# Decoder layers with sparse, stick-breaking and forgetting attention, expert lookup, gated feed-forward

A Trainium2 kernel in raw Bass, and a series of changes to it. Each change is traced through the code, then its result is given.

One program runs a chain of attention and feed-forward stages over 512 tokens and 16 meta columns, with one instruction stream for each engine. The PE streams weight tiles from a four-slot ring and writes PSUM banks, the scalar engine evaluates table functions, the vector engine does norms, masks, selection and residual sums, and the pool engine builds constants, gates diagonals and issues indirect gathers. Engines are ordered by `Signal` semaphores that start with a credit of 4, so `ready(n)` waits for item n and `free(n, depth)` waits until a buffer of that depth may be reused. Within one engine, `Steps` counts the instructions passed to it on an own semaphore, and `steps.wait()` waits until all of them so far have completed. In the expert stage the vector engine picks 16 experts for each head while the pool engine gathers the rows of experts picked before.

## The inputs

The reference program's inputs, by name, type and shape:

~~~text
x: float32 [1, 512, 1024]
c: float32 [1, 1024]
w_ada: float32 [1, 1024, 6144]
b_ada: float32 [1, 6144]
norm1_g: float32 [1, 1024]
norm2_g: float32 [1, 1024]
w_in: float32 [1, 1024, 5704]
rel_bias: float32 [32, 8]
w_proj_a: float32 [1, 512, 1024]
w_proj_b: float32 [1, 512, 1024]
w_out: float32 [1, 1024, 1024]
peer_wq: float32 [1, 1024, 2048]
peer_sub_keys: float32 [1, 8, 2, 128, 128]
peer_u: float32 [1, 16384, 1024]
peer_v: float32 [1, 16384, 1024]
final_g: float32 [1024]
meta_tokens_2: float32 [16, 1024]
norm1_w_2: float32 [1, 1024]
w_in_2: float32 [1, 1024, 2056]
b_fgate_2: float32 [1, 8]
q_norm_w_2: float32 [1, 64]
k_norm_w_2: float32 [1, 64]
w_pool_2: float32 [1, 4, 128, 128]
pool_scale_2: float32 [1, 512]
w_out_2: float32 [1, 1024, 1024]
norm2_w_2: float32 [1, 1024]
w_gate_2: float32 [1, 1024, 2816]
w_up_2: float32 [1, 1024, 2816]
w_down_2: float32 [1, 2816, 1024]
~~~

## The kernel

This version passes the check below. Parts that the changes do not touch are left out, as marked.

~~~python
import concourse.bass as bass
from concourse import mybir
from contextlib import ExitStack, contextmanager
P = 128
D = 1024
KT = D // P
T = 512
TT = T // P
META = 16
L2 = META + T
NH, DH = 8, 64
HP = NH // 2
TOPK = 128
BUCKETS = 32
REL = T + P - 1
PH, NK, PK = 8, 128, 16
ADA = 6 * D // P
FF = 2816 // P
EPS = 1e-6
GATED, TAKEN = -1e30, -3e38
SLOTS = 4
G, GS = 2, 4
GROUPS = PK // G
IDX_SCALE = 64 ** -0.5 * 8 ** -0.5
B_ADA, G1, G2, GF, N1, N2, QN, PS, BF = 0, 48, 56, 64, 72, 80, 88, 90, 94
SMALL = 96
S_QK, S_KI, S_WI, S_V, S_GATE = 0, 20, 21, 22, 30
S_PROJ, S_OUT, S_WQ = 46, 54, 62
S_IN2, S_V2, S_FG, S_POOL, S_OUT2, S_UP, S_DOWN = 78, 90, 94, 95, 96, 104, 148
TILES = 172
SQ0, MS = [0, 8, 16, 24, 40], [0, 1, 2, 3, 12]
class Signal:
    CREDIT = 4
    def __init__(self, sem):
        self.sem = sem
    def ready(self, n):
        return n + 1 + self.CREDIT
    def free(self, n, depth):
        return n + 1 + self.CREDIT - depth
class Steps:
    def __init__(self, eng, sem):
        self.eng, self.sem, self.n, self.shift = eng, sem, 0, 0
    def __call__(self, instruction):
        instruction.then_inc(self.sem, 1)
        self.n += 1
    def wait(self):
        self.eng.wait_ge(self.sem, self.shift + self.n)
    @contextmanager
    def loop(self, count, per):
        with self.eng.Fori(0, count) as i:
            base, shift = self.n, self.shift
            self.shift = shift + i * per
            yield i
            assert self.n - base == per, (self.n - base, per)
        self.n, self.shift = base + per * count, shift
def program(nc, xT, metaT, cond, w_ada, small, onehot, rel_bias, w_stream, sub_keys, experts, outT):
    f32, u32 = mybir.dt.float32, mybir.dt.uint32
    ALU, ACT, AX = mybir.AluOpType, mybir.ActivationFunctionType, mybir.AxisListType.X
    rel_dram = nc.dram_tensor("rel_rows", (NH, REL + 1), f32, kind="Internal").ap()
    ctx = ExitStack()
    with ctx:
        def sb(name, shape, dtype=f32):
            return ctx.enter_context(nc.sbuf_tensor(name, shape, dtype))
        def sem(name):
            return ctx.enter_context(nc.semaphore(name))
# ... lines 66 to 83 left out
        ARENA = 36300
        arena = sb("arena", [P, ARENA])
        used = [0]
        def take(*shape):
            n = 1
            for s in shape:
                n *= s
            a = arena[:, used[0]:used[0] + n]
            used[0] += n
            assert used[0] <= ARENA, used[0]
            if len(shape) == 2:
                a = a.rearrange("p (a b) -> p a b", b=shape[1])
            if len(shape) == 3:
                a = a.rearrange("p (a b c) -> p a b c", b=shape[1], c=shape[2])
            return a
        qk = take(20, T)
        QI, KA, QA, KB, QB = 0, 4, 8, 12, 16
# ... lines 101 to 174 left out
        psum = ctx.enter_context(nc.psum_tensor("psum", [P, 8 * 512], f32))
        def bank(b, width=512, start=0):
            return psum[:, b * 512 + start:b * 512 + start + width]
        def seam(b, width=L2):
            return psum[:, (b + 1) * 512 - META:(b + 1) * 512 - META + width]
        zs_all = [bank(2), bank(3, 384), bank(4, 256), bank(3, 128, 384)]
        us_all = [bank(5), bank(7), bank(5), bank(7)]
        ring_ready = [sem(f"ring_ready{i}") for i in range(SLOTS)]
        x_loaded, vec_loaded, meta_loaded, cond_loaded = (sem(n) for n in (
# ... lines 184 to 189 left out
        consts_done = sem("consts_done")
        signals = {"pe": [], "act": [], "dve": [], "pool": []}
        def signal(engine, name):
            s = Signal(sem(name))
            signals[engine].append(s)
            return s
# ... lines 196 to 211 left out
        score_done = signal("dve", "score_done")
        score_gated = signal("pool", "score_gated")
        staged = signal("dve", "staged")
        s_done = signal("pe", "s_done")
        s_taken = signal("dve", "s_taken")
        exp_done = signal("act", "exp_done")
        p_done = signal("dve", "p_done")
        t_done = signal("pe", "t_done")
        t_taken = signal("act", "t_taken")
        pv_done = signal("pe", "pv_done")
        y_taken = signal("dve", "y_taken")
        z_done = signal("pe", "z_done")
        soft_done = signal("act", "soft_done")
        sp_done = signal("dve", "sp_done")
        sp_gated = signal("pool", "sp_gated")
        u_done = signal("pe", "u_done")
        half_zeroed = signal("pool", "half_zeroed")
        a_done = signal("act", "a_done")
        yb_done = signal("pe", "yb_done")
        yb_taken = signal("dve", "yb_taken")
        key_done = signal("pe", "key_done")
        key_taken = signal("act", "key_taken")
        htok_done = signal("pe", "htok_done")
        htok_taken = signal("act", "htok_taken")
        idx_ready = signal("dve", "idx_ready")
        eslot_done = signal("pool", "eslot_done")
        best_done = signal("dve", "best_done")
        best_exp = signal("act", "best_exp")
        pre_done = signal("dve", "pre_done")
        gelu_done = signal("act", "gelu_done")
        rows_used = signal("dve", "rows_used")
        acc_done = signal("dve", "acc_done")
        f_done = signal("pe", "f_done")
        f_taken = signal("dve", "f_taken")
# ... lines 246 to 253 left out
        o_ready = signal("dve", "o_ready")
        cum_pick = [ident[0:NH, h:h + 1].to_broadcast([NH, P]) for h in range(NH)]
        own = {e: sem(f"{e}_step") for e in ("act", "dve", "pool")}
        held = {e: sem(f"{e}_held") for e in ("act", "dve", "pool", "pe")}
        def start(eng, name):
            for s in signals[name]:
                eng.sem_inc(s.sem, Signal.CREDIT)
        def tell(eng, steps, s):
            steps.wait()
            eng.sem_inc(s.sem, 1)
        block = ctx.enter_context(nc.Block())
        @block.sync
        def _(sp_eng):
            eng = sp_eng
# ... lines 268 to 282 left out
        def _(pe):
            mm = nc.tensor.matmul
            start(pe, "pe")
            def tile(t0, j, q=0, per=0):
                n = t0 + j
                pe.wait_ge(ring_ready[n % SLOTS], 16 * (n // SLOTS + 1) + q * (16 * per // SLOTS))
                return ring[:, n % SLOTS, :].rearrange("p (k m) -> p k m", m=P)
            def norm(c, with_meta):
                for k in range(KT):
                    pe.wait_ge(sq_ready.sem, sq_ready.ready(SQ0[c] + k))
                    if k == 0 and c:
                        pe.wait_ge(ms_ready.sem, ms_ready.ready(MS[c] - 1))
                    if with_meta:
                        mm(seam(2, META), ones[:], sq[:, k % 2, 0:META], start=k == 0, stop=k == KT - 1)
                    mm(bank(3), ones[:], sq[:, k % 2, META:], start=k == 0, stop=k == KT - 1)\
                        .then_inc(sq_used.sem, 1)
            def dense(out, w, rhs):
                for k in range(w.shape[1]):
                    last = mm(out, w[:, k, :], rhs[:, k, :], start=k == 0, stop=k == w.shape[1] - 1)
                return last
# ... lines 303 to 326 left out
            with pe.Fori(0, 2) as q:
                for j in range(4):
                    w = tile(S_V, j, q, 4)
                    pe.wait_ge(dense_dve.sem, dense_dve.free(22 + q * 4 + j, 2))
                    for i in range(TT):
                        for k in range(KT):
                            last = mm(bank(j % 2, P, i * P), hn[:, k, META + i * P:META + (i + 1) * P],
                                      w[:, k, :], start=k == 0, stop=k == KT - 1)
                    last.then_inc(tile_done.sem, 1)
# ... lines 336 to 342 left out
            for i in range(1, TT):
                for h in range(NH):
                    pe.wait_ge(relu_done.sem, relu_done.free(n, 2))
                    r = slice(64 * (h % 2), 64 * (h % 2) + 64)
                    mm(bank(4 + n % 2, P * (i + 1)), qk[r, QI + h // 2, i * P:(i + 1) * P],
                       ki[r, 0:P * (i + 1)], start=True, stop=True).then_inc(idx_done.sem, 1)
                    n += 1
            units = [(e, i) for e in range(2) for i in range(TT)]
            U = len(units)
            pe.wait_ge(relu_done.sem, relu_done.ready(23))
            with pe.Fori(0, HP) as q:
                pe.wait_ge(staged.sem, staged.ready(q))
                for u in range(U + 1):
                    if u < U:
                        e, i = units[u]
                        r = slice(64 * e, 64 * e + 64)
                        pe.wait_ge(s_taken.sem, s_taken.free(q * U + u, 2))
                        mm(bank(2 + u % 2, P * (i + 1)), stage[0][r, i * P:(i + 1) * P],
                           stage[1][r, 0:P * (i + 1)], start=True, stop=True).then_inc(s_done.sem, 1)
                    if u >= 1:
# ... lines 363 to 366 left out
                        for j in range(i + 1):
                            last = nc.tensor.transpose(bank(4 + w % 2, P, j * P),
                                                       logit[w % 2][:, j * P:(j + 1) * P], ident[:])
                        last.then_inc(t_done.sem, 1)
                        if w == 0:
                            pe.wait_ge(y_taken.sem, y_taken.free(q, 1))
                        pe.wait_ge(t_taken.sem, t_taken.ready(q * U + w))
                        for j in range(i + 1):
                            last = mm(bank(6, P, i * P)[64 * e:64 * e + 64, :], stage_v[:, j, 64 * e:64 * e + 64],
                                      probT[w % 2][:, j, :], start=j == 0, stop=j == i)
                        last.then_inc(pv_done.sem, 1)
            pe.wait_ge(y_taken.sem, y_taken.ready(HP - 1))
            with pe.Fori(0, HP) as q:
                pe.wait_ge(staged.sem, staged.ready(HP + q))
                for e in range(2):
                    pe.wait_ge(sp_done.sem, sp_done.free((q * 2 + e) * TT, 1))
                    for i in reversed(range(TT)):
                        mm(zs_all[i], stage[0][:, i * P:(i + 1) * P], stage_h[e][:, i * P:T],
                           start=True, stop=True).then_inc(z_done.sem, 1)
                    for n, i in enumerate(reversed(range(TT))):
                        item = (q * 2 + e) * TT + n
                        pe.wait_ge(sp_gated.sem, sp_gated.ready(item))
                        pe.wait_ge(a_done.sem, a_done.free(item, 2))
                        mm(us_all[n][:, 0:T - i * P], stage[0][:, i * P:(i + 1) * P], stage_h[e][:, i * P:T],
                           start=True, stop=False)
                        mm(us_all[n][:, 0:P], ident[:], strict[:], start=False, stop=False)
                        for j in range(i, TT):
                            last = mm(us_all[n][:, (j - i) * P:T - i * P], neg_tri[:] if j == i else neg_ones[:],
                                      sp[j], start=False, stop=j == TT - 1)
                        last.then_inc(u_done.sem, 1)
                    pe.wait_ge(a_done.sem, a_done.ready((q * 2 + e) * TT + TT - 1))
                    if e == 0:
                        pe.wait_ge(yb_taken.sem, yb_taken.free(q, 1))
                    for i in range(TT):
                        last = mm(bank(6, T - i * P, i * P)[64 * e:64 * e + 64, :],
                                  stage_v[:, i, 64 * e:64 * e + 64], az[i], start=i == 0, stop=i == TT - 1)
                    last.then_inc(yb_done.sem, 1)
            pe.wait_ge(yb_taken.sem, yb_taken.ready(HP - 1))
            pe.wait_ge(dense_act.sem, dense_act.ready(15))
            with pe.Fori(0, 2) as q:
                for j in range(4):
# ... lines 408 to 412 left out
            with pe.Fori(0, 2) as q:
                for j in range(4):
                    w = tile(S_OUT, j, q, 4)
                    pe.wait_ge(dense_dve.sem, dense_dve.free(38 + q * 4 + j, 2))
                    dense(bank(j % 2), w, gates[:, 0:KT, :]).then_inc(tile_done.sem, 1)
            norm(1, False)
            pe.wait_ge(hn_ready.sem, hn_ready.ready(1))
            for n in range(TT):
                pe.wait_ge(htok_taken.sem, htok_taken.free(n, 2))
                for k in range(KT):
                    last = nc.tensor.transpose(bank(4 + 2 * (n % 2), P, k * P), hn[:, k, META + n * P:META + (n + 1) * P],
                                               ident[:])
                last.then_inc(htok_done.sem, 1)
            pe.wait_ge(keys_loaded, 16)
            with pe.Fori(0, 4) as q:
                for j in range(4):
# ... lines 429 to 433 left out
                    for i in range(TT):
                        last = mm(bank(2 + j % 2, P, i * P), qh[j % 2][:, i * P:(i + 1) * P],
                                  keys[:, q * 4 + j, :], start=True, stop=True)
                    last.then_inc(key_done.sem, 1)
            with pe.Fori(0, TT) as n:
                pe.wait_ge(acc_done.sem, acc_done.ready(n))
                for k in range(KT):
                    last = nc.tensor.transpose(bank(4, P, k * P), acc[:, k * P:(k + 1) * P], ident[:])
                last.then_inc(f_done.sem, 1)
            norm(2, False)
            norm(3, True)
            pe.wait_ge(hn_ready.sem, hn_ready.ready(3))
            meta = hn[:, :, 0:META]
            with pe.Fori(0, 3) as q:
                for j in range(4):
# ... lines 449 to 469 left out
            for n in range(8):
                pe.wait_ge(sq_ready.sem, sq_ready.ready(4 * KT + n))
                pe.wait_ge(ms_ready.sem, ms_ready.ready(3 + n))
                mm(seam(2, META), half_ones[:], sq[:, n % 2, 0:META], start=True, stop=True)
                mm(bank(3), half_ones[:], sq[:, n % 2, META:], start=True, stop=True).then_inc(sq_used.sem, 1)
            pe.wait_ge(cum_done.sem, cum_done.ready(0))
            for i in range(TT):
# ... lines 477 to 480 left out
            for h in range(NH):
                pe.wait_ge(cumr_taken.sem, cumr_taken.free(h, 1))
                mm(seam(4, META), cum_pick[h], cum[0:NH, 0:META], start=True, stop=True)
                mm(bank(5), cum_pick[h], cum[0:NH, META:], start=True, stop=True).then_inc(cumr_done.sem, 1)
            pe.wait_ge(cumr_taken.sem, cumr_taken.ready(NH - 1))
            with pe.Fori(0, HP) as q:
                pe.wait_ge(staged.sem, staged.ready(2 * HP + q))
                for u in range(U + 1):
# ... lines 489 to 496 left out
                    if u >= 1:
                        w = u - 1
                        e, i = units[w]
                        item = HP * U + q * U + w
                        pe.wait_ge(p_done.sem, p_done.ready(item))
                        pe.wait_ge(t_taken.sem, t_taken.free(item, 2))
                        nc.tensor.transpose(bank(0, P, (w % 2) * P), logit2[w % 2][:, 0:P], ident[:])
                        for j in range(i + 1):
# ... lines 505 to 507 left out
                        if w == 0:
                            pe.wait_ge(y_taken.sem, y_taken.free(HP + q, 1))
                        pe.wait_ge(t_taken.sem, t_taken.ready(item))
                        out = bank(1, P, i * P)[64 * e:64 * e + 64, :]
                        mm(out, stage2_v[:, TT, 64 * e:64 * e + 64], probT2[w % 2][:, TT, :],
# ... lines 513 to 538 left out
            with pe.Fori(0, 2) as q:
                for m in range(4):
                    pe.wait_ge(o_ready.sem, o_ready.free(q * 4 + m, 2))
                    for c in range(3):
                        w = tile(S_DOWN, 3 * m + c, q, 12)
                        for k in range(min(8, FF - 8 * c)):
                            kk = 8 * c + k
                            last = mm(bank(m % 2), w[:, k, :], act_ff[:, kk, :], start=kk == 0, stop=kk == FF - 1)
                        last.then_inc(tile_done.sem, 1)
        @block.scalar
        def _(act):
# ... lines 550 to 552 left out
            def hold():
                act.sem_inc(held["act"], 1)
# ... lines 555 to 559 left out
            def norm(c, first):
                for k in range(KT):
                    act.wait_ge(sq_used.sem, sq_used.free(SQ0[c] + k, 2))
                    op(sq[:, k % 2, first:], x[:, k, first:], ACT.Square).then_inc(sq_ready.sem, 1)
                act.wait_ge(ms_ready.sem, ms_ready.ready(MS[c]))
                op(rstd[:, first:], rstd[:, first:], ACT.Sqrt).then_inc(root_ready.sem, 1)
# ... lines 566 to 582 left out
            U = len(units)
            def softmax_pair(base, lg, width, copy):
                for u in range(U + 1):
                    if u < U:
                        w = width(units[u][1])
                        act.wait_ge(s_taken.sem, s_taken.ready(base + u))
                        op(lg[u % 2][:, 0:w], lg[u % 2][:, 0:w], ACT.Exp, bias=col[:, 2 + u % 2:3 + u % 2],
                           accum_out=col[:, 4 + u % 2:5 + u % 2]).then_inc(exp_done.sem, 1)
                    if u >= 1:
                        act.wait_ge(t_done.sem, t_done.ready(base + u - 1))
                        act.wait_ge(pv_done.sem, pv_done.free(base + u - 1, 2))
                        copy(u - 1, units[u - 1][1])
            def copy_a(u, i):
                op(probT[u % 2][:, 0:i + 1, :], bank(4 + u % 2, P * (i + 1)).rearrange("p (a b) -> p a b", b=P),
                   ACT.Copy).then_inc(t_taken.sem, 1)
            with act.Fori(0, HP) as q:
                softmax_pair(q * U, logit, lambda i: P * (i + 1), copy_a)
            with steps.loop(HP, 16) as q:
                for e in range(2):
                    act.wait_ge(yb_done.sem, yb_done.free(q * 2 + e, 1))
                    item = (q * 2 + e) * TT
                    act.wait_ge(z_done.sem, z_done.ready(item + TT - 1))
                    for i in reversed(range(TT)):
                        steps(op(az[i], zs_all[i], ACT.Abs))
                    steps.wait()
                    for i in reversed(range(TT)):
                        steps(op(az[i], az[i], ACT.Exp, scale=-1.0))
                    steps.wait()
                    for i in reversed(range(TT)):
                        op(az[i], az[i], ACT.Ln, bias=1.0).then_inc(soft_done.sem, 1)
                    for n, i in enumerate(reversed(range(TT))):
                        act.wait_ge(u_done.sem, u_done.ready(item + n))
                        op(az[i], us_all[n][:, 0:T - i * P], ACT.Exp).then_inc(a_done.sem, 1)
            act.wait_ge(x_ready.sem, x_ready.ready(0))
            norm(1, META)
            for n in range(TT):
                act.wait_ge(htok_done.sem, htok_done.ready(n))
                op(h_tok[:, n, :], psum[:, (4 + 2 * (n % 2)) * 512:(6 + 2 * (n % 2)) * 512], ACT.Copy)\
                    .then_inc(htok_taken.sem, 1)
            with act.Fori(0, 4) as q:
# ... lines 623 to 630 left out
            def best_weights(n):
                act.wait_ge(best_done.sem, best_done.ready(n))
                op(best[:], best[:], ACT.Exp, bias=col[:, 8:9], accum_out=col[:, 9:10])\
                    .then_inc(best_exp.sem, 1)
            def gelus(n):
                for g in range(GROUPS):
                    act.wait_ge(pre_done.sem, pre_done.ready(n + g))
                    op(pre[:, g % GS, :], pre[:, g % GS, :], ACT.Gelu).then_inc(gelu_done.sem, 1)
# ... lines 639 to 663 left out
            def copy_2(u, i):
                steps(op(probT2[u % 2][:, TT, :], bank(0, P, (u % 2) * P), ACT.Copy))
                steps(op(probT2[u % 2][:, 0:i + 1, :],
                         bank(6 + u % 2, P * (i + 1)).rearrange("p (a b) -> p a b", b=P), ACT.Copy))
                steps.wait()
                act.sem_inc(t_taken.sem, 1)
            with steps.loop(HP, 2 * U) as q:
                softmax_pair(HP * U + q * U, logit2, lambda i: META + P * (i + 1), copy_2)
            act.wait_ge(x_ready.sem, x_ready.ready(3))
            norm(4, META)
            with act.Fori(0, FF // 2) as q:
                for j in range(2):
                    act.wait_ge(tile_done.sem, tile_done.ready(S_UP + q * 4 + 2 * j))
                    act.wait_ge(dense_dve.sem, dense_dve.free(71 + q * 2 + j, 2))
                    op(silu[j][:], bank(2 * j), ACT.Silu).then_inc(up_silu.sem, 1)
        @block.gpsimd
        def _(pool):
            start(pool, "pool")
            steps = Steps(pool, own["pool"])
            select = nc.gpsimd.affine_select
            for a, value in ((ident, 0.0), (ones, 1.0), (neg_ones, -1.0), (neg_tri, -1.0),
                             (half_ones, 0.0), (causal, 0.0), (strict, 0.0)):
                steps(nc.gpsimd.memset(a[:], value))
            steps(nc.gpsimd.iota(iota16[:], pattern=[[1, PK]], base=0, channel_multiplier=0,
                                 allow_small_or_imprecise_dtypes=True))
            steps.wait()
            steps(select(out=ident[:], in_=ident[:], compare_op=ALU.not_equal, fill=1.0, base=0,
                         pattern=[[-1, P]], channel_multiplier=1))
            steps(select(out=neg_tri[:], in_=neg_tri[:], compare_op=ALU.is_ge, fill=0.0, base=0,
                         pattern=[[-1, P]], channel_multiplier=1))
            steps(select(out=causal[:], in_=causal[:], compare_op=ALU.is_ge, fill=GATED, base=0,
                         pattern=[[-1, P]], channel_multiplier=1))
            steps(select(out=strict[:], in_=strict[:], compare_op=ALU.is_gt, fill=GATED, base=0,
                         pattern=[[1, P]], channel_multiplier=-1))
            for e in range(2):
                steps.wait()
                steps(nc.gpsimd.memset(half_ones[64 * e:64 * e + 64, 64 * e:64 * e + 64], 1.0))
            steps.wait()
            pool.sem_inc(consts_done, 1)
            with pool.Fori(0, ADA // SLOTS) as q:
                for j in range(SLOTS):
                    pool.wait_ge(ada_used.sem, ada_used.free(q * SLOTS + j, SLOTS))
                    pool.sem_inc(held["pool"], 1)
                    nc.gpsimd.dma_start(ada[:, j, :], w_ada[q * SLOTS + j]).then_inc(ada_ready[j], 16)
            pool.wait_ge(rel_copied.sem, rel_copied.ready(0))
            nc.gpsimd.dma_start(rel_dram[:, 0:REL], rel_row).then_inc(rel_stored, 16)
            pool.wait_ge(rel_stored, 16)
            pool.wait_ge(ada_used.sem, ada_used.ready(ADA - 1))
            nc.gpsimd.dma_start(y[:], bass.AP(tensor=rel_dram.tensor, offset=rel_dram.offset,
                                                 ap=[[1, P], [REL + 1, NH], [1, T]])).then_inc(bias_loaded, 16)
            for i in range(1, TT):
                pool.wait_ge(score_done.sem, score_done.ready(i - 1))
                d = score[:, i * P:(i + 1) * P]
                select(out=d, in_=d, compare_op=ALU.is_ge, fill=GATED, base=0, pattern=[[-1, P]],
                       channel_multiplier=1).then_inc(score_gated.sem, 1)
            pool.wait_ge(y_taken.sem, y_taken.ready(HP - 1))
            for e in range(2):
                steps.wait()
                steps(nc.gpsimd.memset(stage_h[e][64 * (1 - e):64 * (1 - e) + 64, :], 0.0))
            tell(pool, steps, half_zeroed)
            with pool.Fori(0, HP) as q:
                for e in range(2):
                    for n, i in enumerate(reversed(range(TT))):
                        pool.wait_ge(sp_done.sem, sp_done.ready((q * 2 + e) * TT + n))
                        pool.sem_inc(held["pool"], 1)
                        d = sp[i][:, 0:P]
                        select(out=d, in_=d, compare_op=ALU.is_gt, fill=0.0, base=0, pattern=[[1, P]],
                               channel_multiplier=-1).then_inc(sp_gated.sem, 1)
            pool.wait_ge(yb_taken.sem, yb_taken.ready(HP - 1))
            nc.gpsimd.dma_start(keys[:], sub_keys).then_inc(keys_loaded, 16)
            def gathers(n, h):
                for g in range(GROUPS):
                    s = g % GS
                    pool.wait_ge(rows_used.sem, rows_used.free(n + g, GS))
                    pool.sem_inc(held["pool"], 1)
                    steps(nc.gpsimd.tensor_copy(eslot[:, s, :], eidx[:, 0, bass.ds(h * PK + g * G, G)]))
                    steps.wait()
                    pool.sem_inc(held["pool"], 1)
                    for c in range(G):
                        nc.gpsimd.indirect_dma_start(
                            rows[:, s, c, :], None, experts,
                            bass.IndirectOffsetOnAxis(ap=eslot[:, s, c:c + 1], axis=0)).then_inc(rows_ready[s], 16)
            with steps.loop(TT, PH * GROUPS) as j:
                pool.wait_ge(idx_ready.sem, idx_ready.ready(j))
                pool.sem_inc(held["pool"], 1)
                with steps.loop(PH, GROUPS) as h:
                    gathers(j * PH * GROUPS + h * GROUPS, h)
        @block.vector
        def _(dve):
            V = nc.vector
            start(dve, "dve")
            steps = Steps(dve, own["dve"])
            def hold():
                dve.sem_inc(held["dve"], 1)
            def sync():
                steps.wait()
                hold()
            def stt(out, a, s, b, op0, op1):
                return V.scalar_tensor_tensor(out=out, in0=a, scalar=s, in1=b, op0=op0, op1=op1)
            def ttr(out, a, b, op0, op1, accum):
                return V.tensor_tensor_reduce(out=out, in0=a, in1=b, scale=1.0,
                                              scalar=0.0 if op1 == ALU.add else TAKEN,
                                              op0=op0, op1=op1, accum_out=accum)
            def ada_tiles(q, js, n0):
                for j in js:
                    dve.wait_ge(ada_ready[j], 16 * (n0 // SLOTS + 1) + q * 16)
                    sync()
                    steps(ttr(junk_ada, ada[:, j, :],
                              cvec[:], ALU.mult, ALU.add, col[:, j:j + 1]))
                    steps.wait()
                    dve.sem_inc(ada_used.sem, 1)
            def ada_store(q, n0):
                sync()
                steps(V.tensor_tensor(mod[:, bass.ds(q * SLOTS + n0, SLOTS)], col[:, 0:SLOTS],
                                      vec[:, bass.ds(q * SLOTS + (B_ADA + n0), SLOTS)], ALU.add))
# ... lines 779 to 788 left out
            steps.wait()
            def norm(c, first, gain, shift=None, dst=hn):
                dve.wait_ge(sq_used.sem, sq_used.ready(SQ0[c] + KT - 1))
                sums = seam(2) if first == 0 else bank(3)
# ... lines 793 to 856 left out
            U = len(units)
            def finish_unit(base, u, lg, w):
                dve.wait_ge(exp_done.sem, exp_done.ready(base + u))
                steps(V.reciprocal(col[:, 6 + u % 2:7 + u % 2], col[:, 4 + u % 2:5 + u % 2]))
                steps.wait()
                steps(V.tensor_scalar(lg[u % 2][:, 0:w], lg[u % 2][:, 0:w], col[:, 6 + u % 2:7 + u % 2],
                                      None, ALU.mult))
                tell(dve, steps, p_done)
            dve.wait_ge(bias_loaded, 16)
            steps(V.tensor_copy(bias[:], y[:, :, ::-1]))
            with steps.loop(HP, 3 + 5 * U + 1) as q:
# ... lines 868 to 874 left out
                for u in range(U + 1):
                    if u < U:
# ... lines 877 to 882 left out
                        steps(stt(lg, bank(2 + u % 2, w), 0.125, bias[:, q * 2 + e, T - w:T], ALU.mult, ALU.add))
                        sync()
                        steps(ttr(lg, lg, mask[i], ALU.add, ALU.max, col[:, u % 2:u % 2 + 1]))
                        steps.wait()
# ... lines 887 to 895 left out
            with steps.loop(HP, 4 + 2 * TT + 1) as q:
# ... lines 897 to 903 left out
                for e in range(2):
                    item = (q * 2 + e) * TT
                    dve.wait_ge(u_done.sem, u_done.free(item, 1))
                    for n, i in enumerate(reversed(range(TT))):
                        dve.wait_ge(soft_done.sem, soft_done.ready(item + n))
                        steps(stt(sp[i], zs_all[i], 0.0, az[i], ALU.max, ALU.add))
                        tell(dve, steps, sp_done)
# ... lines 911 to 928 left out
                    steps(stt(x[:, m, META:], bank(j % 2), mod[:, bass.ds(q * 4 + (16 + j), 1)], x[:, m, META:],
                              ALU.mult, ALU.add))
                    tell(dve, steps, dense_dve)
            tell(dve, steps, x_ready)
            norm(1, META, gain2, mod[:, 24:32])
            def bc(a, dims, axis):
                return a.unsqueeze(axis).to_broadcast(dims)
            def choose(j, h, n):
                steps(V.tensor_copy(half[:], sc[:, j, bass.ds(h * 2, 2), :]))
                sync()
                for c in range(2):
                    steps(V.max(top[:, c, 0:8], half[:, c, :]))
                sync()
                for c in range(2):
                    steps(V.max_index(topi[:, c, 0:8], top[:, c, 0:8], half[:, c, :]))
                sync()
                for c in range(2):
                    steps(V.match_replace(half[:, c, :], top[:, c, 0:8], half[:, c, :], TAKEN))
                sync()
                for c in range(2):
                    steps(V.max(top[:, c, 8:16], half[:, c, :]))
                sync()
                for c in range(2):
                    steps(V.max_index(topi[:, c, 8:16], top[:, c, 8:16], half[:, c, :]))
                steps(V.tensor_tensor(cand[:], bc(top[:, 0, :], [P, PK, PK], 2), bc(top[:, 1, :], [P, PK, PK], 1), ALU.add))
                sync()
                steps(V.tensor_copy(topf[:], topi[:]))
                flat = cand[:].rearrange("p a b -> p (a b)")
                steps(V.max(best[:, 0:8], flat))
                sync()
                steps(V.max_index(pos[:, 0:8], best[:, 0:8], flat))
                steps(V.tensor_scalar(col[:, 8:9], best[:, 0:1], -1.0, None, ALU.mult))
                sync()
                steps(V.match_replace(flat, best[:, 0:8], flat, TAKEN))
                sync()
                steps(V.max(best[:, 8:16], flat))
                sync()
                steps(V.max_index(pos[:, 8:16], best[:, 8:16], flat))
                tell(dve, steps, best_done)
                steps(V.tensor_single_scalar(pos2[:, 0, :], pos[:], 4, ALU.logical_shift_right))
                steps(V.tensor_single_scalar(pos2[:, 1, :], pos[:], 15, ALU.bitwise_and))
                sync()
                steps(V.tensor_copy(posf[:], pos2[:]))
                sync()
                for c in range(2):
                    hc = hot[:, c, :].rearrange("p (a b) -> p a b", b=PK)
                    steps(V.tensor_tensor(hc, bc(posf[:, c, :], [P, PK, PK], 2), bc(iota16[:], [P, PK, PK], 1), ALU.is_equal))
                sync()
                for c in range(2):
                    hc = hot[:, c, :].rearrange("p (a b) -> p a b", b=PK)
                    steps(V.tensor_tensor(hc, hc, bc(topf[:, c, :], [P, PK, PK], 1), ALU.mult))
                sync()
                for c in range(2):
                    hc = hot[:, c, :].rearrange("p (a b) -> p a b", b=PK)
                    steps(V.tensor_reduce(epart[:, c, :], hc, AX, ALU.add))
                sync()
                steps(stt(eidx[:, 1, bass.ds(h * PK, PK)], epart[:, 0, :], float(NK), epart[:, 1, :], ALU.mult, ALU.add))
                dve.wait_ge(best_exp.sem, best_exp.ready(n))
                hold()
                steps(V.reciprocal(col[:, 10:11], col[:, 9:10]))
                sync()
                steps(V.tensor_scalar(wgt[:, 1, bass.ds(h * PK, PK)], best[:], col[:, 10:11], None, ALU.mult))
            CHOOSE = 1 + 2 + 4 + 2 + 3 + 2 + 3 + 1 + 1 + 2 + 1 + 6 + 1 + 1 + 1
            junks = [junk, psum[:, 6 * 512:8 * 512]]
            def dots(n, slot_count, g):
                s = g % GS
                dve.wait_ge(rows_ready[s], slot_count)
                sync()
                for c in range(G):
                    steps(ttr(junks[c], rows[:, s, c, 0:D], h_cur[:], ALU.mult, ALU.add, pre[:, s, c:c + 1]))
                tell(dve, steps, pre_done)
            def sums(n, h, g):
                s = g % GS
                dve.wait_ge(gelu_done.sem, gelu_done.ready(n))
                steps(V.tensor_tensor(coef[:, s, :], pre[:, s, :], wgt[:, 0, bass.ds(h * PK + g * G, G)], ALU.mult))
                for c in range(G):
                    steps.wait()
                    steps(stt(acc[:], rows[:, s, c, D:], coef[:, s, c:c + 1], acc[:], ALU.mult, ALU.add))
                tell(dve, steps, rows_used)
            GROUP = 2 * G + 1
            def experts_of_head(j, h, also_next):
                base = j * (PH * GROUPS) + h * GROUPS
                for g in range(GROUPS):
                    dots(base + g, j * (PH * GROUPS // GS * 16 * G) + h * (GROUPS // GS * 16 * G)
                         + (g // GS + 1) * 16 * G, g)
                    if g:
                        sums(base + g - 1, h, g - 1)
                if also_next:
                    choose(j + 1, h, j * PH + h + PH)
                sums(base + GROUPS - 1, h, GROUPS - 1)
            def tile_of_tokens(j, also_next):
                sync()
                steps(V.tensor_copy(eidx[:, 0, :], eidx[:, 1, :]))
                steps(V.tensor_copy(wgt[:, 0, :], wgt[:, 1, :]))
# ... lines 1023 to 1037 left out
            with steps.loop(TT - 1, 4 + PH * (GROUPS * GROUP + CHOOSE) + KT) as j:
                tile_of_tokens(j, True)
            tile_of_tokens(TT - 1, False)
            tell(dve, steps, x_ready)
            norm(2, META, vec[:, GF:GF + KT], dst=x)
# ... lines 1043 to 1048 left out
                    tell(dve, steps, dense_dve)
            steps(V.memset(v2[:, TT, :], 0.0))
            steps.wait()
            for j in range(4):
                dve.wait_ge(tile_done.sem, tile_done.ready(S_V2 + j))
                steps(V.tensor_copy(v2[:, 0:TT, j * P:(j + 1) * P], bank(j % 2).rearrange("p (a b) -> p a b", b=P)))
                steps(V.tensor_copy(v2[0:META, TT, j * P:(j + 1) * P], bank(4 + j % 2, P)[0:META, :]))
                tell(dve, steps, dense_dve)
            dve.wait_ge(tile_done.sem, tile_done.ready(S_FG))
            steps(V.tensor_scalar(lf[0:NH, :], seam(6)[0:NH, :], vec[0:NH, BF:BF + 1], None, ALU.add))
            steps.wait()
            steps(stt(lf2[0:NH, :], lf[0:NH, :], -1.0, lf[0:NH, :], ALU.mult, ALU.max))
            tell(dve, steps, fg_done)
            for n in range(8):
                dve.wait_ge(sq_used.sem, sq_used.ready(4 * KT + n))
                steps.wait()
                steps(V.tensor_scalar(rstd[:], seam(2), 1.0 / DH, EPS, ALU.mult, ALU.add))
                tell(dve, steps, ms_ready)
                dve.wait_ge(root_ready.sem, root_ready.ready(4 + n))
                steps(V.reciprocal(rstd[:], rstd[:]))
                steps.wait()
                c = QN + n // 4
                steps(stt(big[:, n, :], big[:, n, :], vec[:, c:c + 1], rstd[:], ALU.mult, ALU.mult))
            steps.wait()
            steps(V.tensor_scalar(big[:, 0:4, :], big[:, 0:4, :], 0.125, None, ALU.mult))
            dve.wait_ge(fg_exp.sem, fg_exp.ready(0))
            steps(stt(lf[0:NH, :], lf[0:NH, :], 0.0, lf2[0:NH, :], ALU.min, ALU.subtract))
            steps.wait()
            steps(V.tensor_tensor_scan(cum[0:NH, :], ones[0:NH, 0:1].to_broadcast([NH, L2]), lf[0:NH, :], 0.0,
                                       ALU.mult, ALU.add))
            tell(dve, steps, cum_done)
# ... lines 1080 to 1094 left out
            with steps.loop(HP, 3 + 5 * U + 1) as q:
# ... lines 1096 to 1103 left out
                for u in range(U + 1):
                    if u < U:
# ... lines 1106 to 1113 left out
                        steps.wait()
                        steps(V.tensor_tensor(lg[:, w - P:w], lg[:, w - P:w], causal[:], ALU.add))
                        sync()
                        steps(V.tensor_reduce(col[:, 2 + u % 2:3 + u % 2], lg, AX, ALU.max, negate=True))
                        tell(dve, steps, s_taken)
# ... lines 1119 to 1147 left out
def tiles(w):
    k, m = w.shape
    return w.reshape(k // P, P, m // P, P).transpose(2, 1, 0, 3).reshape(m // P, P, k)
def columns(vector):
    return vector.reshape(-1, P).T
def kernel(**inputs):
# ... lines 1154 to 1197 left out
    args = [nc.dram_tensor(n, v.shape, mybir.dt.from_np(v.dtype), kind="ExternalInput").ap()
            for n, v in arrays.items()]
    out = nc.dram_tensor("outT", (D, T), mybir.dt.float32, kind="ExternalOutput").ap()
# ... lines 1201 to 1204 left out
~~~

## The check

Each version is built for the chip and then run in the instruction-level simulator with its race detector on. The run must end, and the outputs must be finite and agree with the reference within bounds. A version can fail by a data race (a PSUM bank conflict among them), a semaphore race, a deadlock, NaN or inf, wrong values, a read of memory that it has not written, or a refusal by the build. The simulator fills memory that was never written with NaN and refuses most reads of bytes that still belong to an earlier tile.

## Change 1, to the kernel above

~~~diff
--- before.py
+++ after.py
@@ -1061,7 +1061,6 @@
             tell(dve, steps, fg_done)
             for n in range(8):
                 dve.wait_ge(sq_used.sem, sq_used.ready(4 * KT + n))
-                steps.wait()
                 steps(V.tensor_scalar(rstd[:], seam(2), 1.0 / DH, EPS, ALU.mult, ALU.add))
                 tell(dve, steps, ms_ready)
                 dve.wait_ge(root_ready.sem, root_ready.ready(4 + n))
~~~

The change removes the `steps.wait()` that stands before the `tensor_scalar` write of `rstd` in the vector engine's eight-pass loop over `big`. Two things are to be checked: whether each pass's `stt` has finished reading `rstd` before the next pass's `tensor_scalar` overwrites it, and whether the scalar engine's `Sqrt` on `rstd` stays ordered after both through `ms_ready`.

Each of the eight passes makes three steps: `tensor_scalar` writes `rstd`, `reciprocal` rewrites it, and the `stt` reads it to scale `big[:, n, :]`. Let k be the step count at the start of a pass. `tell(dve, steps, ms_ready)` waits for k+1, and the `steps.wait()` before the `stt` waits for k+2. The `stt` is step k+3, and its only announcement is its increment of the vector engine's own step semaphore.

The next pass now begins with `dve.wait_ge(sq_used.sem, sq_used.ready(4 * KT + n))` alone. The PE sends that signal after waiting for `ms_ready.ready(3 + n)`, which shows the previous pass's `tensor_scalar` done, not its `stt`. No wait for k+3 stands between the two, and no vector instruction does either. From n = 1 on, the write of all 528 columns of `rstd` is unordered against the `stt` still reading them.

`Sqrt` is covered: the `tell` after that write waits for k+4, which includes both, before it raises `ms_ready`. The race is between the `stt` and the `tensor_scalar`.

Verdict: it fails with a data race.

Result: the version failed with a data race.

~~~text
RaceCondition: Single-core race (core 0)
WRITE(rstd) without proper synchronization with prior op READ(rstd) which is DVE instruction #3476, but this WRITE is only synchronized with DVE instructions through #3475.
Prior Instruction I-5631 : DVE TensorScalarPtr wait:S[dve_step]>=2883 out=[dt.float32@arena_set:[[36300, 128], [1, 528]]] in=[dt.float32@arena_set:[[36300, 128], [1, 528]], dt.float32@vec_set+88:[[96, 128], [1, 1]], dt.float32@rstd_set:[[528, 128], [1, 528]]] op0=AluOpType.mult reverse0=False op1=AluOpType.mult reverse1=False apply_transpose=False is_tensor_scalar_addr=False is_scalar_tensor_tensor=True is_tensor_tensor_scan=False negate_second_output=False  update:S[dve_step]++1
[cut]
~~~

## Change 2, to the kernel above

~~~diff
--- before.py
+++ after.py
@@ -941,7 +941,6 @@
                 sync()
                 for c in range(2):
                     steps(V.max_index(topi[:, c, 0:8], top[:, c, 0:8], half[:, c, :]))
-                sync()
                 for c in range(2):
                     steps(V.match_replace(half[:, c, :], top[:, c, 0:8], half[:, c, :], TAKEN))
                 sync()
@@ -957,9 +956,8 @@
                 steps(V.max(best[:, 0:8], flat))
                 sync()
                 steps(V.max_index(pos[:, 0:8], best[:, 0:8], flat))
+                steps(V.match_replace(flat, best[:, 0:8], flat, TAKEN))
                 steps(V.tensor_scalar(col[:, 8:9], best[:, 0:1], -1.0, None, ALU.mult))
-                sync()
-                steps(V.match_replace(flat, best[:, 0:8], flat, TAKEN))
                 sync()
                 steps(V.max(best[:, 8:16], flat))
                 sync()
~~~

The change removes two `sync()` calls in `choose`, each between a `max_index` and a `match_replace`, and moves the `col[:, 8:9]` `tensor_scalar` after the second `match_replace`. Two things are to be checked: whether `match_replace` writes `half` only after `max_index` has read it, and whether the in-place `match_replace` on `flat` is likewise ordered after the `max_index` that fills `pos[:, 0:8]`.

For `half` the order is `max_index` on c = 0 and c = 1, then `match_replace` on c = 0 and c = 1. The c = 1 `max_index` stands between the read and the overwrite of `half[:, 0, :]`, and the c = 0 `match_replace` between those of `half[:, 1, :]`. The Trainium skill, page "VectorE: DVE Perf Modes", reports that one intervening vector op removes a stale read of an earlier op's writes, and counts MATCH_VALUE_LOAD + MATCH_REPLACE_8 as two instructions. A `max_index` produces its indices from the row it reads, so once its writes have landed its reads are over. On the chip, both overwrites of `half` likely come after their readers.

On `flat` the two calls are adjacent. The value load, which takes `best[:, 0:8]`, is the op between the `max_index` and the replacement that writes `flat`. The `sync()` before `max_index` already covers `best[:, 0:8]`.

The moved `tensor_scalar` reads `best[:, 0:1]`, which `match_replace` leaves alone. The next `sync()` covers `col[:, 8:9]`, well before `best_done`. `CHOOSE` still counts 31 steps.

Verdict: it passes the check.

Result: the version passed the check.

## Change 3, to the kernel above

~~~diff
--- before.py
+++ after.py
@@ -941,7 +941,6 @@
                 sync()
                 for c in range(2):
                     steps(V.max_index(topi[:, c, 0:8], top[:, c, 0:8], half[:, c, :]))
-                sync()
                 for c in range(2):
                     steps(V.match_replace(half[:, c, :], top[:, c, 0:8], half[:, c, :], TAKEN))
                 sync()
~~~

The change removes the `sync()` in `choose` between the first pair of `max_index` instructions and the `match_replace` pair that follows. Two things are to be checked: whether each in-place `match_replace` on `half[:, c, :]` takes effect only after `max_index` has read those elements, and whether the `top[:, c, 0:8]` values that `match_replace` reads are already covered by an earlier wait.

Four calls now run without a wait between them: `max_index` reads `half[:, 0, :]`, then `half[:, 1, :]`, and `match_replace` overwrites `half[:, 0, :]`, then `half[:, 1, :]`. The c = 1 `max_index` separates the first reader from its overwrite, and the c = 0 `match_replace` separates the second. The Trainium skill, page "VectorE: DVE Perf Modes", reports that two consecutive vector ops can give a stale read and that one intervening op removes it, so by then the earlier op's writes have landed. A `max_index` forms its indices from the row it reads, so its reads end before those writes do. On the chip, each in-place overwrite likely follows its reader.

`top[:, c, 0:8]` is written by the two `V.max` calls. The `sync()` after them waits for both, and it stands before the `max_index` pair, so everything later in the stream, `match_replace` included, is behind it.

The `sync()` that follows `match_replace` waits for all four calls, so the next `V.max` reads the replaced `half`. A `sync()` is no step, and `CHOOSE` stays 31.

Verdict: it passes the check.

Result: the version passed the check.
